# A change to a kernel

A Trainium2 kernel in Tile. Each change is traced through the code before it is run; then its result is given, and at the end why.

## The inputs

From the reference program:

~~~python
D_MODEL = 1024
BATCH = 1
SEQ = 1024
DEPTH = 2
N_MIXERS = 2
RMS_EPS = 1e-6
ROPE_THETA = 10000.0
Q_BLOCK = 128
MAX_POS_OFFSET = 4096
DA_HEADS = 8
DA_QK_DIM = 64
DA_V_DIM = 2 * DA_QK_DIM
DA_WIDTH = DA_HEADS * DA_V_DIM
MLA_HEADS = 8
MLA_Q_LORA = 384
MLA_KV_LORA = 256
MLA_NOPE = 128
MLA_ROPE = 64
MLA_V = 128
MLA_WIDTH = MLA_HEADS * MLA_V
MLA_IN = MLA_Q_LORA + MLA_KV_LORA + MLA_ROPE + MLA_WIDTH
DEPTH_2 = 1
HEAD_DIM = 64
A_GROUPS = 4
A_WIDTH = A_GROUPS * HEAD_DIM
CHUNK = 128
B_HEADS = 6
B_WIDTH = B_HEADS * HEAD_DIM
DIL_PAIRS = ((128, 1), (512, 4), (2048, 16))
C_HEADS_PER_GROUP = 2
C_GROUPS = len(DIL_PAIRS)
C_HEADS = C_GROUPS * C_HEADS_PER_GROUP
C_WIDTH = C_HEADS * HEAD_DIM
C_DILATIONS = tuple(d for (w, d) in DIL_PAIRS for _ in range(C_HEADS_PER_GROUP))
N_OFFSETS = DIL_PAIRS[0][0] // DIL_PAIRS[0][1] + 1
MIX_WIDTH = A_WIDTH + B_WIDTH + C_WIDTH
IN_WIDTH = 2 * A_WIDTH + 3 * B_WIDTH + 3 * C_WIDTH
D_FF = 2816
CONV_WIDTH = 3
EPS = 1e-6
def setup_inputs(seed=0):
    out = dict(first_inputs(seed))
    for name, value in second_inputs(seed + 1).items():
        if name != "x":
            out[name + "_2"] = value
    return out
def setup_inputs(seed=0):
    import zlib
    import numpy as np
    out = dict(_drawn_inputs(seed))
    spreads = {}
    factors = {'norm_g0': 5.215,
     'lam_q1': 125.824,
     'lam_k1': 64.0,
     'lam_q2': 8.0,
     'lam_k2': 8.0,
     'subln_g': 5.964,
     'ada_b1': 4.129,
     'norm_g1': 8.0,
     'q_a_norm_g': 8.0,
     'kv_a_norm_g': 8.0,
     'g_sgu_2': 5.542,
     'conv_b_2': 4.265,
     'b_sp_2': 2.851}
    for name, (base, spread) in spreads.items():
        noise = np.random.default_rng([zlib.crc32(name.encode()), seed]).standard_normal(out[name].shape)
        drawn = base * np.exp(spread * noise) if base else spread * noise
        out[name] = __import__('jax').numpy.asarray(drawn.astype(out[name].dtype))
    for name, factor in factors.items():
        out[name] = (out[name] * factor).astype(out[name].dtype)
    return out
~~~

## The kernel

This version passes the check below. Parts that the changes do not touch are left out, as marked.

~~~python
import math
from contextlib import ExitStack
from itertools import chain
import concourse.bass as bass
import concourse.tile as tile
from concourse import mybir
from concourse.masks import make_identity
F32 = mybir.dt.float32
F32R = mybir.dt.float32r
I32 = mybir.dt.int32
AF = mybir.ActivationFunctionType
ALU = mybir.AluOpType
AX = mybir.AxisListType.X
PSUM = bass.MemoryType.PSUM
DRAM = bass.MemoryType.DRAM
S = 1024
D = 1024
EPS = 1e-6
BIG = 1e30
ZMAX = 41.0
HP_A = HP_M = HP_C = HP_B = 0
LEAD = 0
ROPE_INV = [10000.0 ** (-i / 32.0) for i in range(32)]
SBUF_TAGS = {
    "h4": (4096, 16),
    "kk": (4096, 4),
    "qq": (4096, 4),
    "ab": (4096, 2),
    "pt": (8192, 4),
    "e": (4096, 3),
    "v": (8192, 1),
    "z": (4096, 2),
    "wr": (2048, 2),
    "wh": (4096, 2),
    "wl": (4096, 2),
    "tb": (4096, 2),
    "t2": (2048, 3),
    "tf": (2048, 3),
}
def alternate(a, b):
    for _ in a:
        next(b, None)
        yield
    yield from b
def drain(g):
    for _ in g:
        pass
def ahead(tc, gen, offset):
    if not offset:
        yield from gen
        return
    while True:
        with tc.high_priority(offset):
            x = next(gen, drain)
        if x is drain:
            return
        yield x
def merge(main, fill):
    for _ in range(LEAD):
        next(fill, None)
    for _ in main:
        next(fill, None)
    drain(fill)
def pace(main, total, early, fill, n):
    w = done = 0
    for x in main:
        w += x or 1
        if next(early, 0) == 0:
            while done < n * w / total:
                next(fill, None)
                done += 1
    drain(early)
    drain(fill)
class Net:
    def __init__(self, ctx, tc, a, stop=None):
        self.tc, self.nc, self.a, self.stop = tc, tc.nc, a, stop
        self.pools = {
            t: ctx.enter_context(tc.tile_pool(name=f"p_{t}", bufs=n)) for t, (_, n) in SBUF_TAGS.items()
        }
        self.cst = ctx.enter_context(tc.tile_pool(name="cst", bufs=1))
        self.sm = ctx.enter_context(tc.tile_pool(name="sm", bufs=4))
        self.ps_s = ctx.enter_context(tc.tile_pool(name="ps_s", bufs=2, space=PSUM))
        self.ps_m = ctx.enter_context(tc.tile_pool(name="ps_m", bufs=2, space=PSUM))
        self.dr = ctx.enter_context(tc.tile_pool(name="dr", bufs=1, space=DRAM))
        self.n = 0
        self.mod = {}
    def t(self, tag, shape, dt=F32):
        self.n += 1
        return self.pools[tag].tile(shape, dt, tag=tag, name=f"{tag}_{self.n}")
    def pm(self, shape=(128, 512), tag="m"):
        self.n += 1
        return self.ps_m.tile(list(shape), F32, tag=tag, name=f"{tag}_{self.n}")
    def pS(self, shape=(128, 1024)):
        self.n += 1
        return self.ps_s.tile(list(shape), F32, tag="s", name=f"s_{self.n}")
    def c(self, shape, name, dt=F32):
        return self.cst.tile(shape, dt, tag=name, name=name)
    def small(self, cols, tag):
        self.n += 1
        bufs = {"nm": 3, "sum": 4, "lse": 2, "ld": 1, "al": 2, "ss": 1}[tag]
        return self.sm.tile([128, cols], F32, tag=tag, name=f"{tag}_{self.n}", bufs=bufs)
    def scratch(self, shape, name):
        return self.dr.tile(shape, F32, tag=name, name=name)
    def lo(self, lo, src, hi, eng=None):
        (eng or self.nc.vector).tensor_sub(lo, src, hi.bitcast(F32))
    def wblock(self, src, k, m, lo_eng=None):
        return self.wload([src], k, m, lo_eng)
    def wload(self, srcs, k, m, lo_eng=None):
# ... lines 109 to 112 left out
        for k0 in range(0, k, step):
            n = min(step, k - k0)
            raw = self.t("wr", [128, n, m])
            for i, src in enumerate(srcs):
                nc.sync.dma_start(
                    raw[:, :, i * mm:(i + 1) * mm],
                    src[k0 * 128:(k0 + n) * 128].rearrange("(k p) m -> p k m", p=128))
            h = hi[:, k0:k0 + n]
            nc.scalar.copy(h, raw)
            self.lo(lo[:, k0:k0 + n], raw, h, lo_eng or nc.gpsimd)
        return [(hi[:, i], lo[:, i]) for i in range(k)]
    def mm3(self, out, ws, rs, start=True, stop=True):
        n, last = 0, 3 * len(ws) - 1
        for (wh, wl), (rh, rl) in zip(ws, rs):
            for l, r in ((wh, rh), (wh, rl), (wl, rh)):
                self.nc.tensor.matmul(out, l, r, start=start and n == 0, stop=stop and n == last)
                n += 1
    def setup(self):
        nc, a = self.nc, self.a
        eye = self.t("t2", [128, 128])
        make_identity(nc, eye)
        self.ident_r = self.c([128, 128], "ident_r", F32R)
        nc.scalar.copy(self.ident_r, eye)
        self.ident = self.ident_r.bitcast(F32)
        self.ones1 = self.c([128, 1], "ones_f")
        nc.vector.memset(self.ones1, 1.0)
        self.ones_r = self.c([128, 128], "ones_r", F32R)
        nc.vector.tensor_copy(self.ones_r, self.ones1.to_broadcast([128, 128]))
        self.eps = self.c([128, 1], "eps")
        nc.vector.memset(self.eps, EPS)
        self.halfpi = self.c([128, 1], "halfpi")
        nc.vector.memset(self.halfpi, math.pi / 2)
        self.inv = self.c([128, 1], "inv4")
        self.col = {}
    def columns(self, tile_name, width, names):
        nc, a = self.nc, self.a
        rows = self.t("t2", [128, 128])
        off = 0
        where = {}
        for nme in names:
            if nme.startswith("conv_w"):
                ap = a["conv_w_2"][0, int(nme[-1])]
            else:
                ap = a[nme]
                if len(ap.shape) == 2:
                    ap = ap[0]
            ap = ap.rearrange("(j p) -> j p", p=128)
            j = ap.shape[0]
            nc.sync.dma_start(rows[off:off + j], ap)
            where[nme] = (off, j)
            off += j
        ps = self.pm((128, 128))
        nc.tensor.transpose(ps[:, 0:off], rows[0:off], self.ident[0:off, 0:off])
        cols = self.c([128, width], tile_name)
        nc.vector.tensor_copy(cols[:, 0:off], ps[:, 0:off])
        for nme, (o, j) in where.items():
            self.col[nme] = cols[:, o:o + j]
    def mask_tile(self, name, op, pattern, mult):
        nc = self.nc
        m = self.t("t2", [128, 128])
        nc.gpsimd.memset(m, 0.0)
        nc.gpsimd.affine_select(m, m, pattern, op, -BIG, base=0, channel_multiplier=mult)
        out = self.c([128, 128], name, F32R)
        nc.scalar.copy(out, m)
        return out
    def rope_tables(self, nme):
        nc, a = self.nc, self.a
        inv = self.inv
        two_pi = 2 * math.pi
        c1 = 6.28125
        r1 = two_pi - c1
        c2 = float(int(r1 * 2 ** 20)) / 2 ** 20
        c3 = two_pi - c1 - c2
        magic = 12582912.0
        lim = 3.1415925
        pi = self.t("e", [128, S], I32)
        nc.sync.dma_start(pi, a[nme].to_broadcast([128, S]))
        ang = self.t("e", [128, S])
        nc.vector.tensor_copy(ang, pi)
        nc.vector.tensor_scalar_mul(ang, ang, inv[:, 0:1])
        k = pi.bitcast(F32)
        nc.vector.tensor_scalar_mul(k, ang, 1.0 / two_pi)
        nc.vector.tensor_scalar_add(k, k, magic)
        nc.vector.tensor_scalar_sub(k, k, magic)
        for cc in (c1, c2, c3):
            nc.vector.scalar_tensor_tensor(ang, k, -cc, ang, ALU.mult, ALU.add)
        nc.vector.tensor_scalar(ang, ang, lim, -lim, ALU.min, ALU.max)
        cos, sin = self.t("tb", [128, S]), self.t("tb", [128, S])
        nc.scalar.activation(k, ang, AF.Abs)
        nc.scalar.activation(cos, k, AF.Sin, bias=self.halfpi, scale=-1.0)
        nc.scalar.activation(sin, ang, AF.Sin)
        self.tabs = (cos, sin)
        self.tc.keep_in_program_order(nc.scalar.preload_act_table_set("natural_log_exp_and_others"))
    def sigmoid(self, sg, z, src):
        nc = self.nc
        nc.scalar.activation(sg, src, AF.Abs)
        nc.scalar.activation(sg, sg, AF.Exp, scale=-1.0)
        nc.scalar.activation(sg, sg, AF.Ln, bias=1.0)
        nc.vector.scalar_tensor_tensor(sg, z, 0.0, sg, ALU.min, ALU.subtract)
        nc.scalar.activation(sg, sg, AF.Exp)
    def silu_small(self, src, n, name):
        nc = self.nc
        out = self.c([128, n], name)
        t = self.small(n, "ss")
        self.sigmoid(t, src, src)
        nc.vector.tensor_mul(out, src, t)
        return out
    def modulation(self, cs, w, bcol, names, tags):
        nc = self.nc
        for g, nme in names:
            acc = self.t(tags[0], [128, 1024])
            for k in range(8):
                wt = self.t(tags[1], [128, 1024])
                nc.sync.dma_start(wt, w[k * 128:(k + 1) * 128, g * 1024:(g + 1) * 1024])
                if k == 0:
                    nc.vector.tensor_scalar_mul(acc, wt, cs[:, 0:1])
                else:
                    nc.vector.scalar_tensor_tensor(acc, wt, cs[:, k:k + 1], acc, ALU.mult, ALU.add)
                yield
            out = self.c([128, 8], nme)
            for i in range(2):
                ps = self.pm((128, 4, 128))
                for j in range(4):
                    b = 4 * i + j
                    nc.tensor.transpose(ps[:, j], acc[:, b * 128:(b + 1) * 128], self.ident)
                nc.vector.reduce_sum(out[:, 4 * i:4 * i + 4], ps, axis=AX)
            nc.vector.tensor_add(out, out, bcol[:, g * 8:(g + 1) * 8])
            self.mod[nme] = out
            yield
    def scale_col(self, g, scale, name):
        out = self.c([128, g.shape[1]], name)
        self.nc.vector.scalar_tensor_tensor(out, scale, 1.0, g, ALU.add, ALU.mult)
        return out
    def stat_acc(self, acc, x, gcol=None, first=False, eng=None):
        nc = self.nc
        if first:
            nc.scalar.activation(acc, x, AF.Square, scale=1.0 if gcol is None else gcol)
            return
        sq = self.t("tf", [128, 512])
        nc.scalar.activation(sq, x, AF.Square, scale=1.0 if gcol is None else gcol)
        (eng or nc.gpsimd).tensor_add(acc, acc, sq)
    def stat_sum(self, acc):
        nc = self.nc
        hi = self.t("t2", [128, 512], F32R)
        nc.scalar.copy(hi, acc)
        lo = self.t("tf", [128, 512], F32R)
        self.lo(lo, acc, hi)
        ps = self.pm()
        nc.tensor.matmul(ps, self.ones_r, hi, start=True, stop=False)
        nc.tensor.matmul(ps, self.ones_r, lo, start=False, stop=True)
        return ps
    def rsqrt_mean(self, out, sums, dim):
        nc = self.nc
        nc.scalar.activation(out, sums, AF.Ln, scale=1.0 / dim, bias=self.eps)
        nc.scalar.activation(out, out, AF.Exp, scale=-0.5)
        return out
    def stat_end(self, acc, dim):
        return self.rsqrt_mean(acc, self.stat_sum(acc), dim)
    def new_xt(self, tags):
        n = 8 // len(tags)
        tiles = [self.t(tag, [128, n, 512]) for tag in tags]
        return tiles, [t[:, i] for t in tiles for i in range(n)]
    def move_xt(self, xs, half, tiles, store):
        n = 8 // len(tiles)
        for g, t in enumerate(tiles):
            ap = xs[g * n * 128:(g + 1) * n * 128, half * 512:(half + 1) * 512].rearrange("(c p) t -> p c t", p=128)
            if store:
                self.nc.sync.dma_start(ap, t)
            else:
                self.nc.sync.dma_start(t, ap)
    def make_h(self, xt, rr, acol, bcol, scaled=None):
        nc = self.nc
        out = []
        for c in range(8):
            if scaled is None:
                t = self.t("tf", [128, 512])
                nc.vector.scalar_tensor_tensor(t, xt[c], acol[:, c:c + 1], rr, ALU.mult, ALU.mult)
            else:
                t = scaled[c]
            h = self.t("h4", [128, 2, 512], F32R)
            nc.scalar.activation(h[:, 0], t, AF.Identity, bias=bcol[:, c:c + 1])
            nc.vector.scalar_tensor_tensor(h[:, 1], t, bcol[:, c:c + 1], h[:, 0].bitcast(F32), ALU.add, ALU.subtract)
            out.append((h[:, 0], h[:, 1]))
        return out
    def load_x(self):
        nc, a = self.nc, self.a
        toks = []
        for i in range(8):
            tk = self.t(("kk", "qq")[i // 4], [128, 1024])
            nc.sync.dma_start(tk, a["x"][0, i * 128:(i + 1) * 128, :])
            toks.append(tk)
            if i == 0:
                nc.sync.dma_start(self.inv, a["inv4"])
                self.columns("cols_a", 88, ["c", "ada_b0", "norm_g0", "subln_g", "norm_g1", "ada_b1", "q_a_norm_g",
                                            "kv_a_norm_g", "c_2"])
        return toks
    def turn_x(self, toks, half):
        nc = self.nc
        tiles, xt = self.new_xt(("pt", "pt"))
        for c in range(8):
            ps = self.pm((128, 4, 128), "mf"[c % 2])
            for i in range(4):
                nc.tensor.transpose(ps[:, i], toks[half * 4 + i][:, c * 128:(c + 1) * 128], self.ident)
            nc.scalar.copy(xt[c], ps.rearrange("p a b -> p (a b)"))
        acc = self.t("t2", [128, 512])
        for c in range(8):
            self.stat_acc(acc, xt[c], first=c == 0)
        return tiles, xt, self.stat_end(acc, D)
    def proj(self, ws, hts, half, rows=128):
        ps = self.pm(tag="f")
        self.mm3(ps[0:rows], ws, hts[half])
        return ps
# ... lines 325 to 329 left out
        t1, t2 = self.t("tf", [128, 512]), self.t("tf", [128, 512])
# ... lines 331 to 395 left out
    def move(self, dst, src):
        self.nc.sync.dma_start(dst.bitcast(F32), src.bitcast(F32))
    def score(self, ps, q, j, kk, ks, stop=True):
        nc = self.nc
        nc.tensor.matmul(ps, q(0, j), kk[:, ks], start=True, stop=False)
        nc.tensor.matmul(ps, q(1, j), kk[:, ks], start=False, stop=stop)
    def v_tiles(self, w, cols, k, rs, perm=1, pair=False):
# ... lines 403 to 413 left out
        for half in range(2):
# ... lines 415 to 421 left out
            for i in range(4):
                nc.tensor.transpose(ps[:, i], src[:, i * 128:i * 128 + 128], self.ident)
            ks = slice(4 * half, 4 * half + 4)
            if pair:
# ... lines 426 to 434 left out
    def silu_block(self, w, cols, hts, box):
# ... lines 436 to 439 left out
        for half in range(2):
            zh = z[:, half * 512:half * 512 + 512]
            ps = self.proj(ws, hts, half)
            sg = self.t("tf", [128, 512])
            nc.scalar.copy(zh, ps)
            self.sigmoid(sg, zh, ps)
            nc.gpsimd.tensor_mul(zh, zh, sg)
            yield
    def exp_row(self, ps, scale):
        nc = self.nc
        nm = self.small(1, "nm")
        nc.vector.reduce_max(nm, ps, axis=AX, negate=True)
        nc.vector.tensor_scalar_mul(nm, nm, scale)
        e = self.t("e", [128, S])
        sm = self.small(1, "sum")
        nc.scalar.activation(e, ps, AF.Exp, bias=nm, scale=scale, accum_out=sm)
        nc.vector.reciprocal(sm, sm)
        return e, sm
    def pt_new(self, n=4):
        return [self.t("pt", [128, 4, 512], F32R) for _ in range(n)]
    def pt_fill(self, pts, p, slot, ktiles):
        nc = self.nc
        qs = slice(slot * 128, slot * 128 + 128)
        for g in range((ktiles + 3) // 4):
            n = min(4, ktiles - 4 * g)
            ps = self.pm((128, 4, 128))
            for i in range(n):
                kt = 4 * g + i
                nc.tensor.transpose(ps[:, i], p[:, kt * 128:(kt + 1) * 128], self.ident)
            hi, lo = pts[2 * g][:, 0:n, qs], pts[2 * g + 1][:, 0:n, qs]
            nc.scalar.copy(hi, ps[:, 0:n])
            self.lo(lo, ps[:, 0:n], hi)
    def pv(self, v, pts):
        ps = self.pm()
        self.mm3(ps, [(v[:, 0, k], v[:, 1, k]) for k in range(8)],
                 [(pts[2 * (k // 4)][:, k % 4], pts[2 * (k // 4) + 1][:, k % 4]) for k in range(8)])
        return ps
    def out_proj(self, w, ots, gcol, xs_in, xs_out, half, tags, stats, accs, box):
        nc = self.nc
        tiles, xt = self.new_xt(tags)
        box += [tiles, xt]
        self.move_xt(xs_in, half, tiles, False)
        for n in range(8):
            ws = self.wblock(w[:, n * 128:(n + 1) * 128], 8, 128)
            ps = self.pm(tag="f")
            self.mm3(ps, ws, ots)
            nc.vector.scalar_tensor_tensor(xt[n], ps, gcol[:, n:n + 1], xt[n], ALU.mult, ALU.add)
            for acc, gc in zip(accs, stats):
                self.stat_acc(acc, xt[n], None if gc is None else gc[:, n:n + 1], first=n == 0, eng=nc.vector)
            yield
        if xs_out is not None:
            self.move_xt(xs_out, half, tiles, True)
    def keep_o(self, o):
        t = self.t("h4", [128, 2, 512], F32R)
        self.nc.scalar.copy(t[:, 0], o)
        self.lo(t[:, 1], o, t[:, 0])
        return t[:, 0], t[:, 1]
    def put_o(self, o, od, c, half, ots):
        if ots is None:
            self.nc.sync.dma_start(od[c, :, half * 512:half * 512 + 512], o)
        else:
            ots[half][c] = self.keep_o(o)
    def load_o(self, od, half, cs, ots, fac=None):
        nc = self.nc
        sl = slice(half * 512, half * 512 + 512)
        for c in cs:
            raw = self.t("tf", [128, 512])
            nc.sync.dma_start(raw, od[c, :, sl])
            if fac is not None and c >= 5:
                fc = self.t("tf", [128, 512])
                g = c - 5
                for e in range(2):
                    nc.sync.dma_start(
                        fc[64 * e:64 * e + 64], fac[2 * g + e:2 * g + e + 1, sl].to_broadcast([64, 512]))
                nc.vector.tensor_mul(raw, raw, fc)
            ots[c] = self.keep_o(raw)
            if c % 2:
                yield
    def last_head(self, att, w0, w1, early, loads, proj):
        w = done = 0
        for x in att:
            w += x or 1
            if w <= w0:
                if next(early, drain) is drain:
                    next(loads, None)
                    next(loads, None)
            else:
                drain(early)
                drain(loads)
                while done * w1 < 8 * (w - w0):
                    next(proj, None)
                    done += 1
        drain(proj)
    def da_attention(self, h, kk, q, box, od, ots=None):
        nc = self.nc
        def end(o, half):
            nc.vector.tensor_mul(o, o, box[1][:, half * 512:half * 512 + 512])
            self.put_o(o, od, h, half, ots)
        for half in range(2):
            pts = self.pt_new()
            for slot in range(4):
                es = []
                for s in range(2):
                    ps = self.pS()
                    for kh in range(2):
                        ks = slice(kh * 512, kh * 512 + 512)
                        self.score(ps[:, ks], q[s], half * 4 + slot, kk[s], ks)
                    es.append(self.exp_row(ps, 0.125))
                (e0, r0), (e1, r1) = es
                nc.gpsimd.tensor_scalar(e1, e1, r1, self.neglam, ALU.mult, ALU.mult)
                nc.vector.scalar_tensor_tensor(e0, e0, r0, e1, ALU.mult, ALU.add)
                self.pt_fill(pts, e0, slot, 8)
                yield
            if half and ots is None:
                end(o, 0)
            ps = self.pv(box[0], pts)
            acc = self.t("t2", [128, 512])
            self.stat_acc(acc, ps, first=True)
            o = self.t("t2", [128, 512])
            nc.scalar.activation(o, ps, AF.Copy, scale=self.subg)
            rr = self.stat_end(acc, 128)
            nc.vector.tensor_mul(o, o, rr)
            if half or ots is not None:
                end(o, half)
    def lambdas(self):
        nc, a = self.nc, self.a
        lam = []
        for i in (1, 2):
            ta, tb = self.t("t2", [128, 64]), self.t("t2", [128, 64])
            nc.sync.dma_start(ta, a[f"lam_q{i}"].rearrange("(o n) -> o n", o=1).to_broadcast([128, 64]))
            nc.sync.dma_start(tb, a[f"lam_k{i}"].rearrange("(o n) -> o n", o=1).to_broadcast([128, 64]))
            nc.vector.tensor_mul(ta, ta, tb)
            l = self.c([128, 1], f"lam{i}")
            nc.vector.reduce_sum(l, ta, axis=AX)
            nc.scalar.activation(l, l, AF.Exp)
            lam.append(l)
        lam_init = 0.8 - 0.6 * math.exp(0.0)
        self.neglam = self.c([128, 1], "neglam")
        nc.vector.tensor_sub(self.neglam, lam[1], lam[0])
        nc.vector.tensor_scalar_add(self.neglam, self.neglam, -lam_init)
        self.subg = self.c([128, 1], "subg")
        nc.vector.tensor_scalar_mul(self.subg, self.col["subln_g"], 1.0 - lam_init)
    def layer0(self):
        nc, a = self.nc, self.a
        toks = self.load_x()
        cs = self.silu_small(self.col["c"], 8, "c_act")
        self.rope_tables("positions")
        mods = lambda *names: self.modulation(cs, a["ada_w0"], self.col["ada_b0"], names, ("h4", "h4"))
        tiles0, xt0, rr0 = self.turn_x(toks, 0)
        drain(mods((1, "scale0")))
        acol = self.scale_col(self.col["norm_g0"], self.mod["scale0"], "acol0")
        tiles1, xt1, rr1 = self.turn_x(toks, 1)
        space = [self.t("z", [128, 2, 512]), self.t("z", [128, 2, 512]), self.t("v", [128, 4, 512])]
        scaled = [t[:, i] for t in space for i in range(t.shape[1])]
        for c in range(8):
            nc.vector.scalar_tensor_tensor(scaled[c], xt0[c], acol[:, c:c + 1], rr0, ALU.mult, ALU.mult)
        drain(mods((0, "shift0")))
        shift = self.mod["shift0"]
        hts = [self.make_h(xt0, rr0, acol, shift, scaled), self.make_h(xt1, rr1, acol, shift)]
        xs0 = self.scratch([D, S], "xs0")
        for half, tiles in enumerate((tiles0, tiles1)):
            self.move_xt(xs0, half, tiles, True)
        if self.stop == "h0":
            return self.dump_h(hts)
        od = self.scratch([8, 128, S], "od0")
        w = a["w_in0"]
        def qk(h, box):
            box.append((yield from self.qk_rope(w, h * 128, 1024 + h * 128, hts)))
        def v(h, box):
            box.append((yield from self.v_tiles(w, 2048 + h * 128, 8, hts)))
        def z(h, box):
            yield from self.silu_block(w, 3072 + h * 128, hts, box)
        box = []
        drain(qk(0, box))
        self.lambdas()
        self.columns("cols_b", 56, ["b_ada_2", "final_norm_g"])
        self.columns("cols_c", 62, ["g_mix_2", "g_ffn_2", "g_sgu_2", "conv_b_2"])
        late = [(a["ada_w0"], "ada_b0", 2, "gate0")] + [
            (a["ada_w1"], "ada_b1", g, n) for g, n in ((1, "scale1"), (0, "shift1"), (2, "gate1"))]
        for h in range(7):
            (kq,), box, b2 = box, [], []
            fill = chain(v(h, b2), qk(h + 1, box), z(h, b2))
            if h < 4:
                wa, ba, g, nme = late[h]
                fill = chain(fill, self.modulation(cs, wa, self.col[ba], [(g, nme)], ("ab", "ab")))
            merge(ahead(self.tc, self.da_attention(h, *kq, b2, od), HP_A), fill)
        (kq,), b2 = box, []
        self.xs1 = self.scratch([D, S], "xs1")
        ots = [[None] * 8, [None] * 8]
        acc = self.t("z", [128, 2, 512])
        xbox = [[], []]
        proj = [
            self.out_proj(a["w_out0"], ots[half], self.mod["gate0"], xs0, self.xs1, half, tags, [None], [acc[:, half]],
                          xbox[half])
            for half, tags in enumerate((("kk", "kk", "ab", "ab"), ("pt", "pt")))]
        self.last_head(
            self.da_attention(7, *kq, b2, od, ots), 4, 4, chain(v(7, b2), z(7, b2)),
            self.load_o(od, 0, range(7), ots[0]), proj[0])
        drain(self.load_o(od, 1, range(7), ots[1]))
        acol = self.scale_col(self.col["norm_g1"], self.mod["scale1"], "acol1")
        res = []
        for half in range(2):
            drain(proj[half])
            res.append(self.make_h(xbox[half][1], self.stat_end(acc[:, half], D), acol, self.mod["shift1"]))
        return res
    def lora_norm(self, w, c0, n, dim, gcol, hts, tags):
        nc = self.nc
        accs = [self.t("t2", [128, 512]) for _ in range(2)]
        raws = []
        for b in range(n):
            ws = self.wblock(w[:, c0 + b * 128:c0 + (b + 1) * 128], 8, 128)
            raw = self.t("e", [128, S])
            for half in range(2):
                ps = self.proj(ws, hts, half)
                r = raw[:, half * 512:half * 512 + 512]
                nc.vector.tensor_copy(r, ps)
                self.stat_acc(accs[half], r, first=b == 0)
            raws.append(raw)
        rrs = [self.stat_end(acc, dim) for acc in accs]
        out = [[], []]
        for b in range(n):
            for half in range(2):
                x = self.t("tf", [128, 512])
                nc.vector.scalar_tensor_tensor(
                    x, raws[b][:, half * 512:half * 512 + 512], gcol[:, b:b + 1], rrs[half], ALU.mult, ALU.mult)
                t = self.t(tags[(2 * b + half) % len(tags)], [128, 2, 512], F32R)
                nc.scalar.copy(t[:, 0], x)
                self.lo(t[:, 1], x, t[:, 0])
                out[half].append((t[:, 0], t[:, 1]))
        return out
    def mla_kpe(self, w, c0, hts, kd):
        nc = self.nc
        ws = self.wload([w[:, c0:c0 + 64]] * 2, 8, 128)
        kpe = self.t("e", [128, S], F32R)
        for half in range(2):
            sl = slice(half * 512, half * 512 + 512)
            ps = self.proj(ws, hts, half)
            t = self.t("tf", [128, 512])
            nc.scalar.copy(t, ps)
            sw = self.t("tf", [128, 512])
            for r in range(4):
                o = r ^ 1
                nc.sync.dma_start(sw[32 * r:32 * r + 32], t[32 * o:32 * o + 32])
            nc.vector.tensor_mul(t, t, self.tabs[0][:, sl])
            nc.vector.scalar_tensor_tensor(sw, sw, self.sgn, self.tabs[1][:, sl], ALU.mult, ALU.mult)
            nc.vector.tensor_add(t, t, sw)
            hi = self.t("tf", [128, 512], F32R)
            nc.scalar.copy(hi, t)
            nc.scalar.copy(kpe[0:64, sl], hi[0:64].bitcast(F32))
# ... lines 689 to 691 left out
    def mla_qpe(self, wq, qa, qpe):
        nc = self.nc
        for g in range(2):
            ws = []
            for k in range(3):
                raw = self.t("wr", [128, 4, 64])
                src = wq[k * 128:(k + 1) * 128, g * 768:(g + 1) * 768].rearrange("p (h m) -> p h m", h=4)
                nc.sync.dma_start(raw, src[:, :, 128:192])
                if k == 0:
                    hi, lo = self.t("wh", [128, 3, 2, 128], F32R), self.t("wl", [128, 3, 2, 128], F32R)
                src = raw.rearrange("p h (i f) -> p i h f", i=2)
                h, l = (x[:, k].rearrange("p i (h f) -> p i h f", h=4) for x in (hi, lo))
                nc.scalar.copy(h, src)
                self.lo(l, src, h, nc.gpsimd)
                ws.append((hi[:, k], lo[:, k]))
            ab = [self.t("pt", [128, 2, S], F32R) for _ in range(2)]
            for half in range(2):
                sl = slice(half * 512, half * 512 + 512)
# ... lines 710 to 715 left out
    def split_psum(self, ps, dst):
        self.nc.scalar.copy(dst[:, 0], ps)
        self.lo(dst[:, 1], ps, dst[:, 0])
    def mla_head(self, h, wq, wkv, qa, ckv, qpe, box):
        nc = self.nc
        ws = self.wblock(wq[:, h * 192:h * 192 + 128], 3, 128)
        qn = []
        for half in range(2):
            t = self.t("h4", [128, 2, 512], F32R)
            self.split_psum(self.proj(ws, qa, half), t)
            qn.append(t)
            yield
        qp = []
        for hl in range(2):
            t = self.t("h4", [128, S], F32R)
            nc.sync.dma_start(t.bitcast(F32), qpe[h, hl:hl + 1].to_broadcast([2, 64, S]))
            qp.append(t)
        ws = self.wblock(wkv[:, h * 256:h * 256 + 128], 2, 128)
        kn = []
        for half in range(2):
            t = self.t("h4", [128, 2, 512], F32R)
            self.split_psum(self.proj(ws, ckv, half), t)
            kn.append(t)
            yield
        box += [qn, qp, kn]
    def mla_v(self, h, wkv, ckv, box):
        box.append((yield from self.v_tiles(wkv, h * 256 + 128, 2, ckv)))
    def mla_attention(self, h, qn, qp, kn, vbox, kpe, zd, od, ots=None):
        nc = self.nc
        scale = 192.0 ** -0.5
        for half in range(2):
            pts = self.pt_new()
            z = self.t("t2", [128, 512])
            nc.sync.dma_start(z, zd[h, :, half * 512:half * 512 + 512])
            for slot in range(4):
                qi = half * 4 + slot
                ql = slice(slot * 128, slot * 128 + 128)
                qs = slice(qi * 128, qi * 128 + 128)
                ps = self.pS()
                for kh in range(2):
                    ks = slice(kh * 512, kh * 512 + 512)
                    o = ps[:, ks]
                    q, k = qn[half], kn[kh]
                    nc.tensor.matmul(o, q[:, 0, ql], k[:, 0], start=True, stop=False)
                    nc.tensor.matmul(o, q[:, 0, ql], k[:, 1], start=False, stop=False)
                    nc.tensor.matmul(o, q[:, 1, ql], k[:, 0], start=False, stop=False)
                    nc.tensor.matmul(o, qp[0][:, qs], kpe[:, ks], start=False, stop=False)
                    nc.tensor.matmul(o, qp[1][:, qs], kpe[:, ks], start=False, stop=True)
                e, r = self.exp_row(ps, scale)
                nc.gpsimd.tensor_scalar(e, e, r, 1.0, ALU.mult, ALU.mult)
                self.pt_fill(pts, e, slot, 8)
                yield
            ps = self.pv(vbox[0], pts)
            o = self.t("t2", [128, 512])
            nc.vector.tensor_mul(o, ps, z)
            self.put_o(o, od, h, half, ots)
    def layer1(self, hts):
# ... lines 773 to 775 left out
        for r in range(4):
            nc.vector.memset(self.sgn[32 * r:32 * r + 32], -1.0 if r % 2 == 0 else 1.0)
        zd = self.scratch([8, 128, S], "zd")
        def zp():
            for h in range(8):
                box = []
                yield from self.silu_block(w, 704 + h * 128, hts, box)
                nc.sync.dma_start(zd[h], box[0])
        zg = zp()
        kd = self.scratch([128, S], "kd")
        qa = self.lora_norm(w, 0, 3, 384, self.col["q_a_norm_g"], hts, ("kk", "kk", "ab"))
        ckv = self.lora_norm(w, 384, 2, 256, self.col["kv_a_norm_g"], hts, ("qq",))
        qpe = self.scratch([8, 2, 64, S], "qpe")
        for g in (self.mla_kpe(w, 640, hts, kd), self.mla_qpe(a["w_q_b"], qa, qpe)):
            for _ in g:
                next(zg)
                next(zg)
        drain(zg)
        kpe = self.t("h4", [128, S], F32R)
        nc.sync.dma_start(kpe.bitcast(F32), kd)
        od = self.scratch([8, 128, S], "od1")
        cs2 = self.silu_small(self.col["c_2"], 8, "c2_act")
        mods = self.modulation(
            cs2, a["w_ada_2"][0], self.col["b_ada_2"],
            [(1, "scale_m"), (0, "shift_m"), (2, "gate_m"), (4, "scale_f"), (3, "shift_f"), (5, "gate_f")], ("tb", "tb"))
        def head(h, box):
            return self.mla_head(h, a["w_q_b"], a["w_kv_b"], qa, ckv, qpe, box)
        def some(g, n):
            for _ in range(n):
                if next(g, 0) == 0:
                    return
                yield
        box = []
        drain(head(0, box))
        for h in range(7):
            cur, box, vbox = box, [], []
            fill = alternate(chain(self.mla_v(h, a["w_kv_b"], ckv, vbox), head(h + 1, box)), some(mods, 8))
            merge(ahead(self.tc, self.mla_attention(h, *cur, vbox, kpe, zd, od), HP_M), fill)
        drain(mods)
        m2 = self.mod
        for nme in ("gate_m", "gate_f"):
            nc.vector.tensor_scalar_add(m2[nme], m2[nme], 1.0)
        fg = self.col["final_norm_g"]
        acol = self.scale_col(self.col["g_mix_2"], m2["scale_m"], "acol2")
        acol_f = self.c([128, 8], "acol2f")
        nc.vector.tensor_mul(acol_f, acol, fg)
        self.xs2 = self.scratch([D, S], "xs2")
        cur, vbox = box, []
        ots = [[None] * 8, [None] * 8]
        accs = [self.t("z", [128, 2, 512]) for _ in range(2)]
        xbox = [[], []]
        proj = [
            self.out_proj(a["w_out1"], ots[half], m2["gate1"], self.xs1, None, half, tags, [None, fg],
                          [accs[half][:, 0], accs[half][:, 1]], xbox[half])
            for half, tags in enumerate((("kk",) * 4, ("pt", "pt")))]
        self.last_head(
            self.mla_attention(7, *cur, vbox, kpe, zd, od, ots), 4, 4, self.mla_v(7, a["w_kv_b"], ckv, vbox),
            self.load_o(od, 0, range(7), ots[0]), proj[0])
        drain(self.load_o(od, 1, range(7), ots[1]))
        hts = []
        for half in range(2):
            drain(proj[half])
            tiles, xt = xbox[half]
            acc, accg = accs[half][:, 0], accs[half][:, 1]
            sums, sums_g = self.stat_sum(acc), self.stat_sum(accg)
            rr = self.rsqrt_mean(acc, sums, D)
            rr2 = self.t("tf", [128, 512])
            nc.vector.tensor_mul(rr2, rr, rr)
            nc.vector.tensor_mul(accg, sums_g, rr2)
            rf = self.rsqrt_mean(accg, accg, D)
            nc.vector.tensor_mul(rf, rf, rr)
            hts.append(self.make_h(xt, rf, acol_f, m2["shift_m"]))
            for c in range(8):
                nc.vector.scalar_tensor_tensor(xt[c], xt[c], fg[:, c:c + 1], rr, ALU.mult, ALU.mult)
            self.move_xt(self.xs2, half, tiles, True)
            if half == 0:
                self.rope_tables("positions_2")
        return hts
    def plain_block(self, w, c0, hts):
        ws = self.wblock(w[:, c0:c0 + 128], 8, 128)
        for half in range(2):
            yield self.proj(ws, hts, half)
    def gelu(self, ps, dst):
        nc = self.nc
        c1 = 2.0 * math.sqrt(2.0 / math.pi)
        nc.scalar.copy(dst, ps)
        t = self.t("tf", [128, 512])
        nc.scalar.activation(t, ps, AF.Square)
        nc.vector.tensor_scalar(t, t, 0.044715 * c1, c1, ALU.mult, ALU.add)
        nc.vector.tensor_mul(t, t, dst)
        sg = self.t("tf", [128, 512])
        self.sigmoid(sg, t, t)
        nc.gpsimd.tensor_mul(dst, dst, sg)
    def mixer_a(self, w, hts, od):
# ... lines 870 to 872 left out
        nc.gpsimd.affine_select(wsp, wsp, [[0, 4], [-1, 128]], ALU.is_ge, 0.0, base=0, channel_multiplier=1)
        ps = self.pm((128, 4, 128))
        for g in range(4):
            nc.tensor.transpose(ps[:, g], wsp[:, g], self.ident)
        wt = self.t("e", [128, 2, 512], F32R)
        self.split_psum(ps.rearrange("p g t -> p (g t)"), wt)
        bsp = self.t("t2", [128, 2, 128])
        for g in range(4):
            nc.sync.dma_start(
                bsp[64 * (g % 2):64 * (g % 2) + 64, g // 2], a["b_sp_2"][0, g:g + 1].to_broadcast([64, 128]))
        for b in range(2):
# ... lines 884 to 888 left out
            for half in range(2):
                ps = self.pm((128, 4, 128))
                for i in range(4):
                    nc.tensor.transpose(ps[:, i], vt[:, (4 * half + i) * 128:(4 * half + i + 1) * 128], self.ident)
                nc.scalar.copy(v[:, :, 4 * half:4 * half + 4].rearrange("p e n c -> p n e c"),
                               ps.rearrange("p n (e c) -> p n e c", e=2))
# ... lines 895 to 950 left out
    def mixer_v(self, w, cols, hts, perm, box):
        box.append((yield from self.v_tiles(w, cols, 8, hts, perm=perm, pair=True)))
    def fold(self, ps, y, e):
        nc = self.nc
        a0, b0 = 64 * e, 64 * (1 - e)
        t = self.t("t2", [128, 512])
        nc.scalar.copy(t[a0:a0 + 64], ps[b0:b0 + 64])
        yv = y[a0:a0 + 64]
        tv, pv = t[a0:a0 + 64], ps[a0:a0 + 64]
        if len(yv.shape) == 3:
            tv, pv = (x.rearrange("p (r i) -> p r i", r=yv.shape[1]) for x in (tv, pv))
        nc.vector.tensor_add(yv, pv, tv)
    def mixer_b_attention(self, p, kk, q, vbox, od, ots=None):
        nc = self.nc
        for half in range(2):
# ... lines 966 to 1003 left out
    def mixer_c_qk(self, w, g, d, hts, box):
        box += yield from self.qk_rope(w, 1664 + g * 128, 2048 + g * 128, hts, perm=d)
    def mixer_c_attention(self, g, d, kk, q, vbox, lse, od):
        nc = self.nc
        y = self.t("z", [128, S])
# ... lines 1009 to 1095 left out
        nc.vector.reduce_max(mx, lv, axis=AX)
# ... lines 1097 to 1101 left out
        nc.vector.reduce_sum(sm, lv, axis=AX)
# ... lines 1103 to 1106 left out
    def mixers(self, hts):
# ... lines 1108 to 1112 left out
        dil = (1, 4, 16)
        def qk(i, box):
            return self.mixer_c_qk(w, i, dil[i], hts, box) if i < 3 else self.mixer_b_qk(w, i - 3, hts, box)
        vcol = lambda i: 2432 + i * 128 if i < 3 else 1280 + (i - 3) * 128
        self.off_b = self.mask_tile("off_b", ALU.is_gt, [[-1, 128]], 1)
        ma = self.mixer_a(w, hts, od)
        box = []
# ... lines 1120 to 1141 left out
        acc = self.t("z", [128, 2, 512])
# ... lines 1143 to 1147 left out
        cs = (0, 1, 2, 3, 5, 6, 7)
        cur, vbox = box, []
# ... lines 1150 to 1158 left out
    def conv(self, ps, j):
        nc = self.nc
        col = lambda i: self.col[f"conv_w{i}"][:, j:j + 1]
        t = self.t("e", [128, S])
        nc.scalar.activation(t, ps, AF.Identity, scale=col(2), bias=self.col["conv_b_2"][:, j:j + 1])
        for i, sh in ((1, 1), (0, 2)):
            nc.vector.scalar_tensor_tensor(t[:, sh:], ps[:, 0:S - sh], col(i), t[:, sh:], ALU.mult, ALU.add)
        return t
# ... lines 1167 to 1244 left out
    def dump_h(self, hts):
        nc = self.nc
        for half in range(2):
            for c in range(8):
                t = self.t("t2", [128, 512])
                nc.vector.tensor_add(t, hts[half][c][0].bitcast(F32), hts[half][c][1].bitcast(F32))
                nc.sync.dma_start(self.a["out"][0, c * 128:(c + 1) * 128, half * 512:half * 512 + 512], t)
    def dump_x(self, xs):
        self.nc.sync.dma_start(self.a["out"][0], xs)
# ... lines 1254 to 1276 left out
def body(tc, a, stop=None):
    with ExitStack() as ctx:
        Net(ctx, tc, a, stop).run()
_INS = [
# ... lines 1281 to 1285 left out
def kernel(**inputs):
# ... lines 1287 to 1292 left out
    given["inv4"] = np.tile(np.array(ROPE_INV, np.float32), 4).reshape(128, 1)
    for n, v in given.items():
        arrays[f"in_{n}_dram"] = v
        aps[n] = nc.dram_tensor(f"in_{n}_dram", v.shape, mybir.dt.from_np(v.dtype), kind="ExternalInput").ap()
    aps["out"] = nc.dram_tensor("out_0_dram", (1, S, D), F32, kind="ExternalOutput").ap()
# ... lines 1298 to 1302 left out
~~~

## The check

Each version is built for the chip and then run in the instruction-level simulator with its race detector on. The run must end, and the outputs must be finite and agree with the reference within bounds. A version can fail by a data race, a semaphore race, a deadlock, NaN or inf, wrong values, a read of memory that it has not written, or a refusal by the build. The simulator fills memory that was never written with NaN and refuses most reads of bytes that still belong to an earlier tile. Tile gives a tile its slot at its first write; tiles of one tag take their slots in the order in which the code first writes them, while other ready work may be reordered; a deadlock over slots is found when the kernel is built.

## Change 1, to the kernel above

~~~diff
--- before.py
+++ after.py
@@ -55,6 +55,11 @@
         if x is drain:
             return
         yield x
+def some(g, n):
+    for _ in range(n):
+        if next(g, drain) is drain:
+            return
+        yield
 def merge(main, fill):
     for _ in range(LEAD):
         next(fill, None)
@@ -140,6 +145,7 @@
         nc.vector.tensor_copy(self.ones_r, self.ones1.to_broadcast([128, 128]))
         self.eps = self.c([128, 1], "eps")
         nc.vector.memset(self.eps, EPS)
+        self.tc.keep_in_program_order(nc.scalar.preload_act_table_set("natural_log_exp_and_others"))
         self.halfpi = self.c([128, 1], "halfpi")
         nc.vector.memset(self.halfpi, math.pi / 2)
         self.inv = self.c([128, 1], "inv4")
@@ -217,28 +223,29 @@
         self.sigmoid(t, src, src)
         nc.vector.tensor_mul(out, src, t)
         return out
-    def modulation(self, cs, w, bcol, names, tags):
+    def modulation(self, cs, w, bcol, names, acc_tag="t2", w_tag="wr", width=512):
         nc = self.nc
         for g, nme in names:
-            acc = self.t(tags[0], [128, 1024])
-            for k in range(8):
-                wt = self.t(tags[1], [128, 1024])
-                nc.sync.dma_start(wt, w[k * 128:(k + 1) * 128, g * 1024:(g + 1) * 1024])
-                if k == 0:
-                    nc.vector.tensor_scalar_mul(acc, wt, cs[:, 0:1])
-                else:
-                    nc.vector.scalar_tensor_tensor(acc, wt, cs[:, k:k + 1], acc, ALU.mult, ALU.add)
-                yield
             out = self.c([128, 8], nme)
-            for i in range(2):
-                ps = self.pm((128, 4, 128))
-                for j in range(4):
-                    b = 4 * i + j
-                    nc.tensor.transpose(ps[:, j], acc[:, b * 128:(b + 1) * 128], self.ident)
-                nc.vector.reduce_sum(out[:, 4 * i:4 * i + 4], ps, axis=AX)
+            self.mod[nme] = out
+            for c0 in range(0, 1024, width):
+                acc = self.t(acc_tag, [128, width])
+                for k in range(8):
+                    wt = self.t(w_tag, [128, width])
+                    nc.sync.dma_start(wt, w[k * 128:(k + 1) * 128, g * 1024 + c0:g * 1024 + c0 + width])
+                    if k == 0:
+                        nc.vector.tensor_scalar_mul(acc, wt, cs[:, 0:1])
+                    else:
+                        nc.vector.scalar_tensor_tensor(acc, wt, cs[:, k:k + 1], acc, ALU.mult, ALU.add)
+                    if k % 2:
+                        yield
+                for i in range(0, width, 512):
+                    ps = self.pm((128, 4, 128))
+                    for j in range(4):
+                        nc.tensor.transpose(ps[:, j], acc[:, i + j * 128:i + (j + 1) * 128], self.ident)
+                    o = (c0 + i) // 128
+                    nc.vector.reduce_sum(out[:, o:o + 4], ps, axis=AX)
             nc.vector.tensor_add(out, out, bcol[:, g * 8:(g + 1) * 8])
-            self.mod[nme] = out
-            yield
     def scale_col(self, g, scale, name):
         out = self.c([128, g.shape[1]], name)
         self.nc.vector.scalar_tensor_tensor(out, scale, 1.0, g, ALU.add, ALU.mult)
@@ -503,10 +510,10 @@
         nc = self.nc
         sl = slice(half * 512, half * 512 + 512)
         for c in cs:
-            raw = self.t("tf", [128, 512])
+            raw = self.t("wr", [128, 512])
             nc.sync.dma_start(raw, od[c, :, sl])
             if fac is not None and c >= 5:
-                fc = self.t("tf", [128, 512])
+                fc = self.t("wr", [128, 512])
                 g = c - 5
                 for e in range(2):
                     nc.sync.dma_start(
@@ -584,11 +591,11 @@
         toks = self.load_x()
         cs = self.silu_small(self.col["c"], 8, "c_act")
         self.rope_tables("positions")
-        mods = lambda *names: self.modulation(cs, a["ada_w0"], self.col["ada_b0"], names, ("h4", "h4"))
+        mods = lambda *names: self.modulation(cs, a["ada_w0"], self.col["ada_b0"], names, "e", "h4", 1024)
         tiles0, xt0, rr0 = self.turn_x(toks, 0)
+        tiles1, xt1, rr1 = self.turn_x(toks, 1)
         drain(mods((1, "scale0")))
         acol = self.scale_col(self.col["norm_g0"], self.mod["scale0"], "acol0")
-        tiles1, xt1, rr1 = self.turn_x(toks, 1)
         space = [self.t("z", [128, 2, 512]), self.t("z", [128, 2, 512]), self.t("v", [128, 4, 512])]
         scaled = [t[:, i] for t in space for i in range(t.shape[1])]
         for c in range(8):
@@ -614,15 +621,14 @@
         self.lambdas()
         self.columns("cols_b", 56, ["b_ada_2", "final_norm_g"])
         self.columns("cols_c", 62, ["g_mix_2", "g_ffn_2", "g_sgu_2", "conv_b_2"])
-        late = [(a["ada_w0"], "ada_b0", 2, "gate0")] + [
-            (a["ada_w1"], "ada_b1", g, n) for g, n in ((1, "scale1"), (0, "shift1"), (2, "gate1"))]
+        late = chain(
+            self.modulation(cs, a["ada_w0"], self.col["ada_b0"], [(2, "gate0")]),
+            self.modulation(cs, a["ada_w1"], self.col["ada_b1"], [(1, "scale1"), (0, "shift1"), (2, "gate1")]))
         for h in range(7):
             (kq,), box, b2 = box, [], []
-            fill = chain(v(h, b2), qk(h + 1, box), z(h, b2))
-            if h < 4:
-                wa, ba, g, nme = late[h]
-                fill = chain(fill, self.modulation(cs, wa, self.col[ba], [(g, nme)], ("ab", "ab")))
+            fill = alternate(chain(v(h, b2), qk(h + 1, box), z(h, b2)), some(late, 5))
             merge(ahead(self.tc, self.da_attention(h, *kq, b2, od), HP_A), fill)
+        drain(late)
         (kq,), b2 = box, []
         self.xs1 = self.scratch([D, S], "xs1")
         ots = [[None] * 8, [None] * 8]
@@ -797,19 +803,14 @@
         cs2 = self.silu_small(self.col["c_2"], 8, "c2_act")
         mods = self.modulation(
             cs2, a["w_ada_2"][0], self.col["b_ada_2"],
-            [(1, "scale_m"), (0, "shift_m"), (2, "gate_m"), (4, "scale_f"), (3, "shift_f"), (5, "gate_f")], ("tb", "tb"))
+            [(1, "scale_m"), (0, "shift_m"), (2, "gate_m"), (4, "scale_f"), (3, "shift_f"), (5, "gate_f")])
         def head(h, box):
             return self.mla_head(h, a["w_q_b"], a["w_kv_b"], qa, ckv, qpe, box)
-        def some(g, n):
-            for _ in range(n):
-                if next(g, 0) == 0:
-                    return
-                yield
         box = []
         drain(head(0, box))
         for h in range(7):
             cur, box, vbox = box, [], []
-            fill = alternate(chain(self.mla_v(h, a["w_kv_b"], ckv, vbox), head(h + 1, box)), some(mods, 8))
+            fill = alternate(chain(self.mla_v(h, a["w_kv_b"], ckv, vbox), head(h + 1, box)), some(mods, 7))
             merge(ahead(self.tc, self.mla_attention(h, *cur, vbox, kpe, zd, od), HP_M), fill)
         drain(mods)
         m2 = self.mod
~~~

### Trace

1. The diff, hunk by hunk.
   - A module-level `some(g, n)` uses `drain` as its exhaustion sentinel. No memory is touched.
   - `setup` gains an activation-table preload after the `eps` memset.
   - `modulation` now works on column chunks of `width`. By default the accumulator is a "t2" tile and the weights are "wr" tiles, both [128, 512]. It yields on odd `k` only, and `self.mod[nme]` is set early.
   - `load_o` moves `raw` and `fc` from "tf" to "wr".
   - `layer0` start: the mods use "e"/"h4" at width 1024, and the second `turn_x` moves ahead of scale0.
   - `layer0` heads: one chained `late`, five steps per head through `alternate`, then `drain(late)`.
   - `layer1`: default tags, the local `some` removed, seven steps instead of eight.
   - `SBUF_TAGS` is not in the diff: "t2" is (2048, 3), "wr" (2048, 2), "e" (4096, 3), "h4" (4096, 16).

2. `some`. `modulation` yields None, and `next(g, drain) is drain` holds only at exhaustion. The old test `== 0` gave the same result. Both layers reach the global name, and `drain` is defined above it. Nothing fails here.

3. The preload. It is wrapped in `keep_in_program_order`, as in `rope_tables`, and only the ScalarE table is involved. `rope_tables` later uses `AF.Sin`; the Trainium skill's ScalarE page says the compiler back end puts a table load before any activation that needs one. No tile is read, so this closes.

4. Arithmetic of the chunked `modulation`. At width 512, `c0` is 0 then 512, `i` is 0 only, and `o = (c0 + i) // 128` gives 0 then 4. Four transposes fill [128, 4, 128] (2048 bytes, one bank), and `reduce_sum` writes `out[:, 0:4]`, then `out[:, 4:8]`. At width 1024, `i` is 0 and 512, with `o` 0 and 4, reading `acc` columns 0:512 and 512:1024. The DRAM slice starts at `g * 1024 + c0`. All eight columns are written before the `tensor_add`. Values are right if it runs.

5. Is `self.mod` read before it is filled? In `layer0`, scale0 and shift0 are drained before their reads. gate0, scale1, shift1 and gate1 are used after `drain(late)`. In `layer1`, `drain(mods)` precedes `m2`. The reads are traced after the writes.

6. The early part of `layer0`. Two `turn_x` calls hold four "pt" tiles, which is all four slots. In "t2", `rr0` and the second `acc` are live while `stat_sum` writes `hi`: three tiles in three slots. That fits exactly, and no modulation accumulator is in "t2" there, since these calls name "e" for it. scale0 then uses one "e" slot and rotating "h4" slots whose `wt` tiles die at each VectorE step. This place fits.

7. Now the heads: how far does `late` get before each attention tail? `da_attention` yields once per slot, so four times per half. `merge` has `LEAD = 0` and calls `next(fill, None)` after each yield. `alternate` advances its second generator once per step; if the first runs out, `yield from b` still advances it once. The number of yields in `v_tiles` and `qk_rope` is partly left out, but it does not alter this count.
   Head 0:
   - after slot 0, `late` allocates the gate0 `acc` and does k = 0, 1, then yields;
   - after slot 1, k = 2, 3;
   - after slot 2, k = 4, 5;
   - after slot 3, k = 6, 7, and it yields at k = 7, inside the `k` loop.
   The transposes of that `acc` lie after the loop, so they are traced only at the fifth step, after half 1's slot 0.

8. What is traced between the fourth and fifth steps? Half 0's tail. `ps = self.pv(box[0], pts)` takes an "m" bank. `acc = self.t("t2", [128, 512])` is written by the Square activation. `o = self.t("t2", [128, 512])` is written by `nc.scalar.activation(o, ps, AF.Copy, scale=self.subg)`. Then `stat_end` calls `stat_sum`, where `hi = self.t("t2", [128, 512], F32R)` is written by `nc.scalar.copy(hi, acc)`.

9. How many "t2" tiles are live at the write of `hi`? The modulation `acc` (its transposes are still to come), the attention `acc` (read by `self.lo(lo, acc, hi)`, rewritten by `rsqrt_mean`, read as `rr`), and `o` (read by `nc.vector.tensor_mul(o, o, rr)` and later by `end`). That is three tiles in three slots, and `hi` is a fourth. In the earlier version the modulation accumulator was in "ab", so the tail's own three fitted.

10. Can some slot come free through reordering?
   - Attention `acc` and `o` last until `tensor_mul(o, o, rr)` or later, which needs `rr`, which needs the ones-matmuls in `stat_sum`, which need `hi`.
   - The modulation `acc` is freed by its four transposes. Its VectorE steps are already traced and could finish, but the transposes write `ps = self.pm((128, 4, 128))`, tag "m".
   - In "m" the code order is: `pv`'s bank, then `stat_sum`'s `ps = self.pm()`, then two banks in `pt_fill` for half 1 slot 0, then the modulation's bank.
   First writes of a tag keep code order, so the transposes cannot take a bank before `stat_sum`'s matmul has written its own.

11. The cycle: `hi` waits for a "t2" slot; the only one not held by the tail itself is the modulation `acc`; its release waits for transposes into "m"; that tile waits behind the `stat_sum` tile in "m"; its first matmul reads `hi`. Could the modulation `acc` take its slot after `hi` instead? No, since its first write, at k = 0, is earlier in "t2" order. No timing opens the cycle, as every edge is a tag order or a data dependency. It is already met in head 0.

12. Step 9 should be checked for a hidden extra slot: `self.pools` builds each pool with `bufs=n` from `SBUF_TAGS`, and `t` passes no `bufs`. Only three exist. `HP_A = 0` makes `ahead` a plain pass-through, so trace order is as counted.

13. The remaining places. In `layer1`, `mla_attention` holds `z` and `o` in "t2", and with the modulation `acc` that makes three; it calls no `stat_sum`, so it appears to fit, with unseen lines of `v_tiles` unaccounted for. In `load_o`, `raw` is freed by `keep_o`, and at most `raw` and `fc` share the two "wr" slots. Neither place precedes the finding.

14. Weighing: the values and the read order hold up, and the new operands keep their former engines and memories. The slot cycle in "t2" and "m" at the first attention tail is certain on every schedule and would be found while the kernel is built. The expected outcome is a deadlock over slots.

Verdict before the run: it deadlocks (chance of passing: 4 in 100).

### Result

The version deadlocked.

~~~text
DeadlockException: Deadlock detected!
Tile wr_286_1398 (needed by I-1399, InstDMACopy from kernel.py::122) is waiting for a slot of tag 'wr' of pool 'p_wr' (bufs=2); all of that tag's slots are held by wr_253_1251, wr_254_1254.
Tile t2_233_1165 (needed by I-1166, InstTensorCopy from kernel.py::264) is waiting for a slot of tag 't2' of pool 'p_t2' (bufs=3); all of that tag's slots are held by t2_168_839, t2_231_1161, t2_232_1163.
Tile e_280_1376 (needed by I-1378, InstActivation from kernel.py::462) is waiting for a slot of tag 'e' of pool 'p_e' (bufs=3); all of that tag's slots are held by e_242_1187, e_257_1265, e_276_1364.
Tile s_295_1452 (needed by I-1453, InstMatmult from kernel.py::407) is waiting for a slot of tag 's' of pool 'ps_s' (bufs=2); all of that tag's slots are held by s_278_1368, s_291_1440.
If the tiles on a line above must be live at the same time, raise bufs= for their tag or give some of them another tag.
  line 1299, in kernel: with tile.TileContext(nc, schedule_with_timeline_sim=True) as tc:
~~~

## Trying a fix

Steps 9 to 11 found this fault. In the message, t2_233_1165 is `hi`, written at kernel.py::264, `nc.scalar.copy(hi, acc)`; t2_168_839 is the modulation accumulator, t2_231_1161 the attention `acc` and t2_232_1163 `o`. The repair takes the modulation accumulator out of "t2".

~~~diff
--- before.py
+++ after.py
@@ -224,5 +224,5 @@
         nc.vector.tensor_mul(out, src, t)
         return out
-    def modulation(self, cs, w, bcol, names, acc_tag="t2", w_tag="wr", width=512):
+    def modulation(self, cs, w, bcol, names, acc_tag="z", w_tag="wr", width=512):
         nc = self.nc
         for g, nme in names:
~~~

The tail then keeps "t2" to its own three tiles. In "z", a head needs its gate tile, dead before the next head's, plus one accumulator: two slots. The final "z" tiles come after `drain(late)` and `drain(mods)`. The 2048-byte chunk fits a 4096-byte slot, so space is unchanged. The risk is a left-out "z" use in `v_tiles`, `qk_rope` or `silu_block`, or a second slot fault hidden so far; both look unlikely. Chance of passing: 87 in 100.

The patched version passed the check.

The run confirms that no slot cycle is left and that the values agree; the patched version was not run on a chip. The patch cures the fault for the check and keeps the rest of the change. It gives up a spare "z" slot: successive heads' gate tiles may overlap less. That `silu_block` takes its tile from "z", and that other fill code does not, was guessed at left-out lines. The new default also covers `layer1`.

## Why change 1 failed

The deciding rule, that tiles of one tag are first written in code order, is given with the check. With the "m" order of step 11 it makes the count of live tiles in code order binding here: other work may be reordered, but no later tile of the same tag can be written ahead of the one that waits. Before the change the accumulator was in "ab", so it held none of the three "t2" slots that the attention tail needs. The waits on "wr", "e" and "s" likely follow from this one.

On a chip. The build stops while the instructions are being ordered, so no program exists and nothing reaches a chip.

The trace in hindsight. Steps 7 to 11 decided it: the yield at `k = 7` ahead of the transposes, four "t2" tiles for three slots, and the "m" order that closes the cycle. The message confirms the shortage; it does not print the "m" edge. Step 7 notes that the yields of `v_tiles` and `qk_rope` are left out; `alternate` advances `late` once per fill step either way. Step 13 leaves the `layer1` fit open because of unseen lines of `v_tiles`; the patched version does not settle it, since its new default moves that accumulator to "z" as well.

To carry over. When a generator interleaved with another moves its accumulator to a tag the other also uses, count the tiles of that tag that are live together at the other's peak use, including an accumulator still held across a yield. If they outnumber the slots, and the accumulator's last reader waits by data or tag order for work that needs the missing slot, the accumulator's last reader can be traced before that peak, or some of the tiles given another tag, or the tag another slot.
